# A change to a kernel

A Trainium2 kernel in raw Bass. Each change is traced through the code before it is run; then its result is given, and at the end why.

## The inputs

From the reference program:

~~~python
D_MODEL = 1024
BATCH = 1
SEQ = 256
DEPTH = 2
CHUNK = 64
PLE_DIM = 256
NORM_EPS = 1e-6
A_HEADS = 8
A_KV_HEADS = 2
A_GROUP = A_HEADS // A_KV_HEADS
A_HEAD_DIM = 64
A_WINDOW = 128
A_WINDOW_CHUNKS = A_WINDOW // CHUNK
ROPE_THETA = 10000.0
B_HEADS = 4
B_HEAD_DIM = 128
B_WIDTH = B_HEADS * B_HEAD_DIM
B_CONV = 4
C_WIDTH = 512
C_BLOCKS = 8
C_BLOCK_DIM = C_WIDTH // C_BLOCKS
C_CONV = 4
LRU_C = 8.0
PEER_HEADS = 8
PEER_NKEYS = 128
PEER_EXPERTS = PEER_NKEYS * PEER_NKEYS
PEER_QDIM = 256
PEER_HALF = PEER_QDIM // 2
PEER_TOPK = 16
PEER_TOKEN_BLOCK = 128
A_Q_DIM = A_HEADS * A_HEAD_DIM
A_KV_DIM = A_KV_HEADS * A_HEAD_DIM
IN_SIZES = (A_Q_DIM, A_KV_DIM, A_KV_DIM, 3 * B_WIDTH, B_HEADS, B_HEADS, B_WIDTH, C_WIDTH, C_WIDTH, D_MODEL, D_MODEL, D_MODEL)
IN_COLS = sum(IN_SIZES)
kernel_name = 'hybrid_swa_deltanet_rglru_peer_trunk'
~~~

The reference program's inputs, by name, type and shape:

~~~text
x: float32 [1, 256, 1024]
p: float32 [2, 1, 256, 256]
positions: int32 [1, 256]
norm_mix: float32 [2, 1024]
w_in: float32 [2, 1024, 6920]
attn_sinks: float32 [2, 8]
dn_conv: float32 [2, 4, 1536]
dn_a_log: float32 [2, 4]
dn_dt_bias: float32 [2, 4]
dn_norm: float32 [2, 128]
lru_conv_w: float32 [2, 4, 512]
lru_conv_b: float32 [2, 512]
lru_w_a: float32 [2, 8, 64, 64]
lru_b_a: float32 [2, 512]
lru_w_i: float32 [2, 8, 64, 64]
lru_b_i: float32 [2, 512]
lru_lambda: float32 [2, 512]
w_branch_a: float32 [2, 512, 1024]
w_branch_b: float32 [2, 512, 1024]
w_branch_c: float32 [2, 512, 1024]
w_out: float32 [2, 1024, 1024]
norm_ffn: float32 [2, 1024]
peer_w_q: float32 [2, 1024, 2048]
peer_sub_keys: float32 [2, 8, 2, 128, 128]
peer_u: float32 [2, 16384, 1024]
peer_v: float32 [2, 16384, 1024]
norm_ple: float32 [2, 1024]
ple_w_gate: float32 [2, 1024, 1024]
ple_w_proj: float32 [2, 256, 1024]
norm_final: float32 [1024]
~~~

## The kernel

This version passes the check below. Parts that the changes do not touch are left out, as marked.

~~~python
from contextlib import ExitStack
import numpy as np
import concourse.bass as bass
from concourse import mybir
D_MODEL, SEQ, DEPTH, CHUNK = 1024, 256, 2, 64
A_HEADS, A_KV, A_DH = 8, 2, 64
B_HEADS, B_DH, C_WIDTH = 4, 128, 512
PLE_DIM = 256
HEADS, NKEYS, TOPK = 8, 128, 16
EPS = 1e-6
ROPE_THETA = 10000.0
LRU_C = 8.0
P = 128
KT = D_MODEL // P
MT_ = SEQ // P
RING = 4
HIGHS = 2
STREAM = ([f"bqkv{i}" for i in range(6)] + ["aq0", "aq1", "akv", "cx0", "cx1", "bg0", "bg1"]
# ... lines 19 to 24 left out
NPAIR = len(STREAM)
assert NPAIR % RING == 0
AT = {name: n for n, name in enumerate(STREAM)}
# ... lines 28 to 30 left out
def split_units(pair, unit=0):
    return 2 * (pair - sum(w < pair for w in WHOLE)) + unit + 1
MOVING, _at = {}, 0
for _name, _n in [("norm1", 4), ("ya", 2), ("ob", 2), ("yc", 2), ("mix", 4), ("norm2", 4), ("coef", 64), ("norm3", 4)]:
    MOVING[_name] = _at
# ... lines 36 to 47 stand in the diff
                  ("ba", 4), ("bi", 4), ("lam", 4), ("dnorm", 1), ("sink", A_HEADS), ("alog", B_HEADS),
                  ("dt", B_HEADS), ("wba", KT * 8)]:
# ... lines 50 to 56 stand in the diff
    AX = mybir.AxisListType.X
    ADD, SUB, MUL, MAX = ALU.add, ALU.subtract, ALU.mult, ALU.max
    ctx = ExitStack()
    with ctx:
        start_of = {}
        def sb(name, shape, dt=f32):
            start_of[name] = (nc.sbuf_base + 31) // 32 * 32
            return ctx.enter_context(nc.sbuf_tensor(name, shape, dt))
        def over_(name, shape, dt, under, words=0):
            return nc.alloc_sbuf_tensor_at(name, shape, dt, offset=start_of[under] + 4 * words)
        ring = [sb(f"ring{i}", [P, 2048]) for i in range(RING)]
        low = [over_(f"low{i}", [P, 2048], f32r, f"ring{i}") for i in range(RING)]
        high = [sb(f"high{i}", [P, 2048], f32r) for i in range(HIGHS)]
        h = sb("h", [P, KT, SEQ])
        n = sb("n", [P, KT, SEQ])
        n_low = over_("n_low", [P, KT, SEQ], f32r, "n")
# ... lines 73 to 92 stand in the diff
        def area(at, *shape):
            size = int(np.prod(shape))
            v = big[:, at:at + size]
            if len(shape) == 2:
                v = v.rearrange("p (a b) -> p a b", a=shape[0])
            elif len(shape) == 3:
                v = v.rearrange("p (a b c) -> p a b c", a=shape[0], b=shape[1])
            return v
        def two(b):
            return bank[b][:, :].rearrange("p (u t) -> p u t", u=2)
        def four(b):
            return bank[b][:, :].rearrange("p (u t) -> p u t", u=4)
        ident, ones, tri = c("ident"), c("ones"), c("tri")
# ... lines 106 to 169 left out
        beta = tiny[:, 136:144].rearrange("p (m a) -> p m a", m=2)
        ag = tiny[:, 144:152].rearrange("p (m a) -> p m a", m=2)
        gs = tiny[:, 152:184].rearrange("p (m k a) -> p m k a", m=2, k=4)
        egs = tiny[:, 184:216].rearrange("p (m k a) -> p m k a", m=2, k=4)
# ... lines 174 to 199 stand in the diff
        trig = sem("trig")
        stored = sem("stored")
        stored_out = sem("stored_out")
        class Order:
            def __init__(self, engine, chain):
                self.engine, self.chain, self.n = engine, chain, 0
            def link(self, ins):
                self.n += 1
                ins.then_inc(self.chain, 1)
                self.engine.wait_ge(self.chain, self.n)
# ... lines 210 to 224 stand in the diff
                o.link(nc.vector.tensor_scalar(turns, turns, -12582912.0, None, ADD))
                step1 = 6.28125
                step2 = round((2 * np.pi - step1) * 2 ** 20) / 2 ** 20
                step3 = float(2 * np.pi - step1 - step2)
# ... lines 229 to 238 left out
                nc.vector.tensor_scalar(sin[:, :], sin[:, :], c("sign"), None, MUL).then_inc(setup2, 1)
# ... lines 240 to 249 left out
        with nc.Fori(0, DEPTH) as layer:
            with nc.Block() as block:
                @block.sync
                def _(sync):
# ... lines 254 to 259 stand in the diff
                    with sync.Fori(1, NPAIR // RING) as lap:
                        for i in range(RING):
                            sync.wait_ge(S["used"], (lap - 1) * (2 * RING) + 2 * (i + 1))
                            load(i, layer * NPAIR + lap * RING + i)
                @block.tensor
                def _(pe):
                    mmul = nc.tensor.matmul
                    def arrived(pair, lap=None):
                        i, k = pair % RING, 16 * (pair // RING + 1)
                        pe.wait_ge(slot[i], k if lap is None else lap * 16 + k)
                        return ring[i]
                    def parts(pair, unit, lap=None):
                        k = split_units(pair, unit)
                        pe.wait_ge(S["low_ready"], k if lap is None else lap * (2 * RING) + k)
                        return high[pair % HIGHS], low[pair % RING]
                    def moving(name, step=None):
                        pe.wait_ge(S["x_low"], MOVING[name] + step + 1)
                    def product(dst, w, at, x_high, x_low, first, final, loose=False):
                        w_high, w_low = w[0][:, at:at + P], w[1][:, at:at + P]
                        mmul(dst, w_high, x_high, start=first, stop=False, skip_group_check=loose)
                        mmul(dst, w_high, x_low, start=False, stop=False, skip_group_check=loose)
                        return mmul(dst, w_low, x_high, start=False, stop=final, skip_group_check=loose)
                    def norm_sums(k, b=6):
                        for t in range(KT):
                            if t % 2 == 0:
# ... lines 285 to 293 stand in the diff
                            for t in range(KT):
                                if fresh and not u and t % 2 == 0:
                                    moving(fresh, t // 2)
                                last = product(two(base + use % 2)[:, u, :], w, (u * KT + t) * P,
                                               n_high[:, t, :], n_low[:, t, :], t == 0, t == KT - 1)
                            last.then_inc(S["used"], 1)
                    use = iter(range(27))
# ... lines 301 to 315 left out
                    last.then_inc(S["ba_full"], 1)
                    for name in ("aq0", "aq1", "akv", "cx0"):
                        fill(name)
                    pe.wait_ge(S["pj_free"], 9)
                    for u in range(5):
                        last = mmul(two(4 + u // 2)[:, u % 2, :], c("rot"), z[:, 12 + u, :], start=True, stop=True)
                    last.then_inc(S["rot_full"], 1)
                    for m in range(MT_):
                        last = nc.tensor.transpose(bank[7][:, m * P:(m + 1) * P], z[:, 17, m * P:(m + 1) * P], ident)
                    last.then_inc(S["rot_full"], 1)
                    for name in ("cx1", "bg0", "bg1", "cy0"):
                        fill(name)
                    pe.wait_ge(S["roped"], 1)
                    pe.wait_ge(S["vtok_ready"], 1)
                    for m in range(MT_):
                        for hd in range(A_HEADS):
                            half_ = slice(64 * (hd // 4), 64 * (hd // 4) + 64)
# ... lines 333 to 336 left out
                        last.then_inc(S["scores_full"], 1)
                    fill("cy1")
                    pe.wait_ge(S["l2sq_ready"], 1)
                    pe.wait_ge(S["masked"], 6)
                    for b in range(4):
                        last = mmul(bank[2 + b][:, :], ones, l2[:, 2 * b:2 * b + 2, :], start=True, stop=True)
                    last.then_inc(S["l2_full"], 1)
                    fill("ga0")
                    pe.wait_ge(S["normed"], 1)
                    for hd in range(A_HEADS):
                        last = nc.tensor.transpose(four(6 + hd // 4)[:, hd % 4, :], sc0[:, hd, :], ident)
                    last.then_inc(S["pt_full"], 1)
                    pe.wait_ge(S["normed"], 2)
                    pe.wait_ge(S["l2_root"], 4)
# ... lines 351 to 365 left out
                    for m in range(MT_):
                        chunk = c("chunk")
# ... lines 368 to 435 left out
                    for ch in range(SEQ // CHUNK):
# ... lines 437 to 455 left out
                        last.then_inc(S["o_full"], 1)
                        if ch < 3:
                            for hd, at in heads(m):
                                last = mmul(bank[7][:, at], lo[rows, m, at], vn[rows, at], start=True, stop=True)
                            last.then_inc(S["s_full"], 1)
                        if ch == 0:
                            fill("gc3")
                    pe.wait_ge(S["xc_ready"], 1)
                    pe.wait_ge(S["o_ready"], 4)
# ... lines 465 to 468 left out
                    last.then_inc(S["used"], 2)
                    pe.wait_ge(S["osq_ready"], 1)
                    for k, b in enumerate((7, 2)):
                        last = mmul(bank[b][:, :], ones, osq[:, 2 * k:2 * k + 2, :], start=True, stop=True)
                    last.then_inc(S["osum_full"], 1)
                    y_parts = {"ya": (n_high[:, 0:4, :], n_low[:, 0:4, :]), "ob": (n_high[:, 4:8, :], n_low[:, 4:8, :]),
                               "yc": (yc_high, yc_low)}
                    for q, (name, y) in enumerate((("wa0", "ya"), ("wa1", "ya"), ("wb0", "ob"), ("wb1", "ob"),
                                                   ("wc0", "yc"), ("wc1", "yc"))):
                        moving(y, 1)
                        if q < 2:
                            pe.wait_ge(S["lru_gates"], 8)
                        else:
                            pe.wait_ge(S["br_read"], q - 1)
                        for u in range(2):
# ... lines 484 to 488 left out
                            last.then_inc(S["used"], 1)
                    pe.wait_ge(S["br_read"], 6)
                    for i, b in enumerate((7, 2, 3, 4)):
                        for u in range(2):
# ... lines 493 to 498 left out
                            last.then_inc(S["used"], 1)
# ... lines 500 to 503 left out
                    pe.wait_ge(S["pj_free"], 35)
                    for m in range(MT_):
                        for hs in range(16):
                            b = 2 + (4 * m + hs // 4) % 6
                            if m and hs == 8:
                                pe.wait_ge(S["sub_ready"], 2)
                            last = mmul(four(b)[:, hs % 4, :], qt[:, hs, m * P:(m + 1) * P],
                                        w[:, hs * P:(hs + 1) * P], start=True, stop=True)
# ... lines 512 to 518 stand in the diff
                    pe.wait_ge(S["sub_ready"], 8)
                    for m in range(MT_):
# ... lines 521 to 546 stand in the diff
                                last = product(two(2 + t // 2)[:, t % 2, :], w, (e * KT + t) * P,
                                               n_high[:, at, :], n_low[:, at, :],
# ... lines 549 to 560 stand in the diff
                            norm_sums(3, 2)
                        for k in range(2):
                            at = (t * 2 + k) * P
                            last = mmul(two(PLE_BANKS[t // 2])[:, t % 2, :], w[:, at:at + P], ple[:, k, :],
                                        start=k == 0, stop=k == 1)
                    last.then_inc(S["used"], 2)
# ... lines 567 to 569 left out
                def _(act):
                    A = nc.scalar.activation
                    o = Order(act, S["achain"])
                    def used(units, lap=None):
                        act.wait_ge(S["used"], units if lap is None else lap * (2 * RING) + units)
                    def split(pair, unit, lap=None):
                        if pair in WHOLE or pair >= NPAIR:
                            return
                        if not unit:
                            i, k = pair % RING, 16 * (pair // RING + 1)
                            act.wait_ge(slot[i], k if lap is None else lap * 16 + k)
                        if pair >= HIGHS:
                            used(2 * (pair - HIGHS) + unit + 1, lap)
                        cols = slice(unit * 1024, (unit + 1) * 1024)
                        A(high[pair % HIGHS][:, cols], ring[pair % RING][:, cols], ACT.Copy).then_inc(S["high_ready"], 1)
                    def empty(name, use, out_, func, lap=None, base=0):
                        pair = AT[name]
                        split(pair + HIGHS, 0, lap)
                        used(2 * (pair + 1), lap)
                        A(out_, two(base + use % 2), func).then_inc(S["pj_free"], 1)
                        split(pair + HIGHS, 1, lap)
                    def split_moving(dst, src):
                        A(dst, src, ACT.Copy).then_inc(S["x_high"], 1)
                    def split_n(k, i):
                        act.wait_ge(S["n_ready"], 4 * (k - 1) + i + 1)
                        split_moving(n_high[:, 2 * i:2 * i + 2, :], n[:, 2 * i:2 * i + 2, :])
                    use = iter(range(27))
# ... lines 597 to 600 left out
                    def square(k, i):
                        if k > 1:
                            act.wait_ge(S["h_new"], 4 * (k - 2) + i + 1)
                        A(sq[:, 2 * i:2 * i + 2, :], h[:, 2 * i:2 * i + 2, :], ACT.Square).then_inc(S["squares"], 1)
                    def root(k, b=6):
                        act.wait_ge(S["sums"], k)
                        A(rms, bank[b][:, 0:SEQ], ACT.Sqrt, scale=1.0 / D_MODEL, bias=eps[:, :]).then_inc(S["rms_ready"], 1)
# ... lines 608 to 618 left out
                    for i in range(6):
                        act.wait_ge(S["conv_ready"], i + 1)
# ... lines 621 to 686 left out
                    for k in range(4):
                        A(lt[:, k, :], lr[:, k, :], ACT.Tanh, scale=lrs[:, k:k + 1]).then_inc(S["tanh_ready"], 1)
                    act.wait_ge(S["osum_full"], 1)
                    for k, b in enumerate((7, 2)):
                        A(ors[:, 2 * k:2 * k + 2, :], two(b), ACT.Sqrt, scale=1.0 / B_DH, bias=eps[:, :])\
                            .then_inc(S["o_root"], 1)
                    act.wait_ge(S["tanh_ready"], 4)
                    A(lroot[:, :, :], lt[:, :, :], ACT.Sqrt).then_inc(S["lru_sqrt"], 1)
# ... lines 695 to 697 left out
                    act.wait_ge(S["yb_ready"], 1)
# ... lines 699 to 703 left out
                    act.wait_ge(S["yc_ready"], 1)
# ... lines 705 to 710 left out
                    for half_ in range(2):
                        split(wo0 + half_, 0)
                        split(wo0 + half_, 1)
                        act.wait_ge(S["br_read"], 5 + half_)
# ... lines 715 to 729 left out
                    act.wait_ge(S["sub_full"], 1)
                    for k in range(8):
                        if k == 4:
                            used(2 * (AT["keys"] + 1))
                        A(sub[:, k // 4, (k % 4) * 512:(k % 4 + 1) * 512], bank[2 + k % 6][:, :], ACT.Copy)\
                            .then_inc(S["sub_ready"], 1)
# ... lines 736 to 738 left out
                    def gelus(laps, done):
                        with act.Fori(0, laps) as lap:
                            for i in range(done, done + RING):
                                empty(f"u{i}", 35 + i, act_h[:, bass.ds(lap * (2 * RING) + 2 * i, 2), :],
                                      ACT.Gelu_apprx_tanh, lap)
                    gelus(6, 0)
                    act.wait_ge(S["exp_in"], 1)
                    A(picks[:, :, 2, :], picks[:, :, 2, :], ACT.Exp).then_inc(S["exp_out"], 1)
# ... lines 747 to 789 stand in the diff
                        square(3, i)
                    root(3, 2)
                    for i in range(4):
                        split_n(3, i)
                    split(AT["pg1"], 0)
# ... lines 795 to 798 left out
                def _(pool):
                    TT = nc.gpsimd.tensor_tensor
                    def lower(pair, lap=None):
                        for unit in range(2):
                            k = split_units(pair, unit)
                            pool.wait_ge(S["high_ready"], k if lap is None else lap * (2 * RING) + k)
                            cols = slice(unit * 1024, (unit + 1) * 1024)
                            TT(low[pair % RING][:, cols], ring[pair % RING][:, cols],
                               high[pair % HIGHS][:, cols].bitcast(f32), SUB).then_inc(S["low_ready"], 1)
                    def lower_all(first, end):
                        laps = (end - first) // RING
                        with pool.Fori(0, laps) as lap:
                            for i in range(RING):
                                lower(first + i, lap)
                        for pair in range(first + laps * RING, end):
# ... lines 814 to 827 stand in the diff
                    V = nc.vector
                    o = Order(dve, S["vchain"])
                    TS, TT, STT = V.tensor_scalar, V.tensor_tensor, V.scalar_tensor_tensor
                    def over(ap, count):
                        return ap.unsqueeze(1).to_broadcast([P, count, ap.shape[1]])
                    def along(ap, count):
                        return ap.unsqueeze(2).to_broadcast([P, ap.shape[1], count])
                    def used(name):
                        dve.wait_ge(S["used"], 2 * (AT[name] + 1))
                    def lower(name, step, dst, src, high_):
                        dve.wait_ge(S["x_high"], MOVING[name] + step + 1)
                        TT(dst, src, high_.bitcast(f32), SUB).then_inc(S["x_low"], 1)
# ... lines 840 to 842 left out
                    def normalise(k, weight):
                        dve.wait_ge(S["rms_ready"], k)
                        o.link(V.reciprocal(rstd, rms))
                        for i in range(4):
                            for t in (2 * i, 2 * i + 1):
                                last = STT(n[:, t, :], h[:, t, :], s(weight)[:, t:t + 1], rstd, MUL, MUL)
                            last.then_inc(S["n_ready"], 1)
                        for i in range(4):
                            lower_n(f"norm{k}", i)
                    def conv(dst, src, w, bias=None):
                        units = range(len(src))
                        for u in units:
                            last = TS(dst[u], src[u], w[u][3], None, MUL) if bias is None else \
                                TS(dst[u], src[u], w[u][3], bias[u], MUL, ADD)
                        for tap in (2, 1, 0):
                            o.link(last)
                            back = 3 - tap
# ... lines 860 to 866 stand in the diff
                        us = (2 * i, 2 * i + 1)
                        w = s("bconv")
                        conv([cv[:, u, :] for u in us], [z[:, u, :] for u in us],
                             [[w[:, 4 * u + k:4 * u + k + 1] for k in range(4)] for u in us]).then_inc(S["conv_ready"], 1)
                    dve.wait_ge(S["ba_full"], 1)
# ... lines 872 to 875 left out
                    STT(sa, sp, -1.0, sp, MUL, MAX).then_inc(S["sp_in"], 1)
                    dve.wait_ge(S["sp_exp"], 3)
# ... lines 878 to 892 left out
                    last.then_inc(S["alpha_ready"], 1)
                    dve.wait_ge(S["rot_full"], 1)
# ... lines 895 to 898 left out
                    TT(qk[:, :, :], qk[:, :, :], ropet[:, :, :], ADD).then_inc(S["roped"], 1)
                    scale = float(A_DH) ** -0.5
                    dve.wait_ge(S["scores_full"], 1)
                    for b in range(2):
                        STT(sc0[:, 4 * b:4 * b + 4, :], four(2 + b), scale, over(c("mask0"), 4), MUL, ADD)\
                            .then_inc(S["masked"], 1)
                    dve.wait_ge(S["scores_full"], 2)
                    for b in range(4):
                        STT(sc1[:, 2 * b:2 * b + 2, :], two(4 + b), scale, over(c("mask1"), 2), MUL, ADD)\
                            .then_inc(S["masked"], 1)
                    dve.wait_ge(S["masked"], 6)
# ... lines 910 to 913 left out
                    TT(esink, over(s("sink"), 2), mx, SUB).then_inc(S["rowmax_ready"], 1)
                    dve.wait_ge(S["exps_ready"], 17)
                    o.link(TT(den, den, esink, ADD))
                    o.link(V.reciprocal(den, den))
                    TT(sc0[:, :, :], sc0[:, :, :], along(den[:, 0, :], P), MUL).then_inc(S["normed"], 1)
                    TT(sc1[:, :, :], sc1[:, :, :], along(den[:, 1, :], SEQ), MUL).then_inc(S["normed"], 1)
                    dve.wait_ge(S["l2_root"], 4)
                    o.link(V.reciprocal(l2[:, :, :], l2[:, :, :]))
                    dve.wait_ge(S["silu_ready"], 4)
                    STT(cv[:, 0:4, :], cv[:, 0:4, :], float(B_DH) ** -0.5, l2[:, 0:4, :], MUL, MUL)
                    TT(cv[:, 4:8, :], cv[:, 4:8, :], l2[:, 4:8, :], MUL).then_inc(S["qkn_ready"], 1)
                    dve.wait_ge(S["pv_full"], 1)
# ... lines 926 to 1000 left out
                        V.tensor_copy(vn[rows, :], bank[3 + ch % 2][rows, :]).then_inc(S["vn_ready"], 1)
# ... lines 1002 to 1039 left out
                    for q, name in enumerate(("wa0", "wa1", "wb0", "wb1", "wc0", "wc1")):
                        used(name)
                        for k in range(2):
                            t = 4 * (q % 2) + 2 * k
                            gate = z[:, 30 + 8 * (q // 2) + t:32 + 8 * (q // 2) + t, :]
# ... lines 1045 to 1057 left out
                    for i, bk in enumerate((7, 2, 3, 4)):
                        used(f"wo{i}")
                        TT(h[:, 2 * i:2 * i + 2, :], h[:, 2 * i:2 * i + 2, :], two(bk), ADD).then_inc(S["h_new"], 1)
# ... lines 1061 to 1078 left out
                    dve.wait_ge(S["sub_ready"], 8)
                    iota16 = c("iota")[:, 0:TOPK]
                    shape4 = [P, HEADS, TOPK, TOPK]
                    for m in range(MT_):
# ... lines 1083 to 1091 left out
                        keys_ = topf[:, m, :].rearrange("p (h s k) -> p h s k", s=2, k=TOPK)
# ... lines 1093 to 1103 left out
                        gate = picks[:, m, 2, :].rearrange("p (h k) -> p h k", k=TOPK)
# ... lines 1105 to 1107 left out
                    last.then_inc(S["exp_in"], 1)
                    dve.wait_ge(S["exp_out"], 1)
                    for m in range(MT_):
                        gate = picks[:, m, 2, :].rearrange("p (h k) -> p h k", k=TOPK)
                        o.link(V.tensor_reduce(gsum[:, m, :], gate, AX, ADD))
                        o.link(V.reciprocal(gsum[:, m, :], gsum[:, m, :]))
                        TT(gate, gate, along(gsum[:, m, :], TOPK), MUL).then_inc(S["picks_ready"], 1)
                    dve.wait_ge(S["tr_full"], 1)
                    for m in range(MT_):
# ... lines 1117 to 1142 stand in the diff
                        t = slice(2 * (i % 4), 2 * (i % 4) + 2)
# ... lines 1144 to 1152 stand in the diff
                    normalise(3, "n_ple")
                    used("pp")
                    for i in range(4):
                        dve.wait_ge(S["pj_free"], 100 + i)
                        o.link(TT(mixt, two(PLE_BANKS[i]), z[:, 2 * i:2 * i + 2, :], MUL))
                        last = TT(h[:, 2 * i:2 * i + 2, :], h[:, 2 * i:2 * i + 2, :], mixt, ADD)
                        last.then_inc(S["h_new"], 1)
                        dve.wait_ge(S["h_new"], 9 + i)
            nc.all_engine_barrier(sems_to_clear=layer_sems)
        with nc.Block() as block:
            @block.scalar
            def _(act):
                nc.scalar.activation(sq[:, :, :], h[:, :, :], ACT.Square).then_inc(S["squares"], 1)
                act.wait_ge(S["sums"], 1)
                nc.scalar.activation(rms, bank[2][:, 0:SEQ], ACT.Sqrt, scale=1.0 / D_MODEL, bias=eps[:, :])\
                    .then_inc(S["rms_ready"], 1)
            @block.tensor
            def _(pe):
                pe.wait_ge(S["squares"], 1)
                for t in range(KT):
                    last = nc.tensor.matmul(bank[2][:, 0:SEQ], ones, sq[:, t, :], start=t == 0, stop=t == KT - 1)
                last.then_inc(S["sums"], 1)
            @block.vector
            def _(dve):
                dve.wait_ge(S["rms_ready"], 1)
                nc.vector.reciprocal(rstd, rms).then_inc(S["rstd_ready"], 1)
                dve.wait_ge(S["rstd_ready"], 1)
                for t in range(KT):
                    nc.vector.scalar_tensor_tensor(n[:, t, :], h[:, t, :], c("final")[:, t:t + 1], rstd, MUL, MUL)\
                        .then_inc(S["n_ready"], 1)
            @block.sync
            def _(sync):
                for half_ in range(2):
                    sync.wait_ge(S["n_ready"], 4 * half_ + 4)
                    sync.dma_start(out[:, 4 * half_:4 * half_ + 4, :], n[:, 4 * half_:4 * half_ + 4, :])\
                        .then_inc(stored_out, 16)
                sync.wait_ge(stored_out, 32)
def constants():
    p = np.arange(P)
# ... lines 1192 to 1201 stand in the diff
    put("blk", same)
    put("chunk", np.repeat(chunk[:, None] == np.arange(2)[None, :], P, axis=1))
    levels = []
    for level in range(6):
        size = 1 << level
        levels.append((p[:, None] // (2 * size) == p[None, :] // (2 * size))
                      & (p[:, None] // size % 2 == 0) & (p[None, :] // size % 2 == 1))
    put("level", np.concatenate(levels, 1))
    half = A_DH // 2
    partner = p // A_DH * A_DH + (p + half) % A_DH
    put("rot", p[:, None] == partner[None, :])
    for m, name in enumerate(("mask0", "mask1")):
        q, k = (m * P + p)[:, None] // CHUNK, np.arange((m + 1) * P)[None, :] // CHUNK
        put(name, np.where((k == q) | (k == q - 1), 0.0, -1e30))
# ... lines 1216 to 1222 stand in the diff
def pairs(u):
    return u.reshape(-1, 2, P, 1024).transpose(0, 2, 1, 3).reshape(-1, P, 2048)
def lay_out(x, p, positions, norm_mix, w_in, attn_sinks, dn_conv, dn_a_log, dn_dt_bias, dn_norm, lru_conv_w,
# ... lines 1226 to 1232 stand in the diff
    stream = np.empty((DEPTH * NPAIR, P, 2048), np.float32)
    small = np.zeros((DEPTH, P, NSMALL), np.float32)
    for l in range(DEPTH):
        aq, ak, av, bqkv, bbeta, balpha, bgate, cx, cy, ga, gb, gc = np.split(w_in[l], np.cumsum(sizes)[:-1], axis=1)
        base = l * NPAIR
# ... lines 1238 to 1274 left out
    return {
        "stream": stream,
        "small": small,
        "p": np.ascontiguousarray(p[:, 0].transpose(0, 2, 1).reshape(DEPTH, 2, P, SEQ).transpose(0, 2, 1, 3)),
# ... lines 1279 to 1284 stand in the diff
    from concourse.bass_utils import run_bass_kernel_spmd as _run
    arrays = lay_out(**{k: np.asarray(v) for k, v in inputs.items()})
    nc = _bacc.Bacc("TRN2", target_bir_lowering=False, num_devices=1, dynamic_dma_scratch_size=1024)
# ... lines 1288 to 1294 stand in the diff
~~~

## The check

Each version is built for the chip and then run in the instruction-level simulator with its race detector on. The run must end, and the outputs must be finite and agree with the reference within bounds. A version can fail by a data race, a semaphore race, a deadlock, NaN or inf, wrong values, a read of memory that it has not written, or a refusal by the build. The simulator fills memory that was never written with NaN and refuses most reads of bytes that still belong to an earlier tile.

## Change 1, to the kernel above

~~~diff
--- before.py
+++ after.py
@@ -36,12 +36,17 @@
     _at += _n
 CONST = {}
 _at = 0
-for _name, _n in [("ident", P), ("ones", P), ("tri", P), ("blk", P), ("chunk", 2 * P), ("level", 6 * P),
-                  ("rot", P), ("mask0", P), ("mask1", 2 * P), ("iota", P), ("freq", 1), ("sign", 1),
-                  ("final", KT)]:
+for _name, _n in [("ident", P), ("ones", P), ("iota", P), ("freq", 1), ("sign", 1), ("final", KT)]:
     CONST[_name] = (_at, _at + _n)
     _at += _n
 NCONST = _at
+MIXC = {}
+_at = 0
+for _name, _n in [("tri", P), ("blk", P), ("chunk", 2 * P), ("level", 6 * P), ("rot", P), ("mask0", P),
+                  ("mask1", 2 * P)]:
+    MIXC[_name] = (_at, _at + _n)
+    _at += _n
+NMIXC = _at
 SMALL = {}
 _at = 0
 for _name, _n in [("n_mix", KT), ("n_ffn", KT), ("n_ple", KT), ("bconv", 48), ("cconv", 16), ("cbias", 4),
@@ -50,7 +55,7 @@
     SMALL[_name] = (_at, _at + _n)
     _at += _n
 NSMALL = _at
-def build_trunk(nc, stream, small_in, p_in, x_in, pos_in, const_in, out):
+def build_trunk(nc, stream, small_in, p_in, x_in, pos_in, const_in, mixc_in, out):
     f32, f32r, i32, u32 = mybir.dt.float32, mybir.dt.float32r, mybir.dt.int32, mybir.dt.uint32
     ALU = mybir.AluOpType
     ACT = mybir.ActivationFunctionType
@@ -73,20 +78,19 @@
         n_high = sb("n_high", [P, KT, SEQ], f32r)
         big = sb("big", [P, 32768])
         const = sb("const", [P, NCONST])
+        mixc = sb("mixc", [P, NMIXC])
         small = sb("small", [P, NSMALL])
         ple = sb("ple", [P, 2, SEQ])
         cos = sb("cos", [P, SEQ])
         sin = sb("sin", [P, SEQ])
         tiny = sb("tiny", [P, 320])
         eps = sb("eps", [P, 1])
-        hot1 = over_("hot1", [P, 16, P], f32, "n_high")
-        hot2 = over_("hot2", [P, 16, P], f32, "n")
         picks_ = sb("picks", [P, 6, P])
         route = sb("route", [P, 3, SEQ])
         bank = [ctx.enter_context(nc.psum_tensor(f"bank{i}", [P, 512], f32)) for i in range(8)]
         def c(name):
-            a, b = CONST[name]
-            return const[:, a:b]
+            a, b = CONST[name] if name in CONST else MIXC[name]
+            return (const if name in CONST else mixc)[:, a:b]
         def s(name):
             a, b = SMALL[name]
             return small[:, a:b]
@@ -174,26 +178,30 @@
         bg_ = tiny[:, 216:224].rearrange("p (m a) -> p m a", m=2)
         nea = tiny[:, 224:228]
         lrs = tiny[:, 228:232]
+        HALF = NKEYS // 2
         GROUPS = SEQ // 4
-        GATE_BANKS = (6, 7, 0, 1)
+        hot1 = [mixc[:, b * 768:b * 768 + 512].rearrange("p (k i) -> p k i", k=4) for b in range(2)]
+        hot2 = [mixc[:, b * 768 + 512:(b + 1) * 768].rearrange("p (k j) -> p k j", k=4) for b in range(2)]
+        assert 2 * 768 <= NMIXC
         PLE_BANKS = (6, 7, 0, 1)
         def sem(name):
             return ctx.enter_context(nc.semaphore(name))
         slot = [sem(f"slot{i}") for i in range(RING)]
         names = """
-            small_in used low_ready x_low squares sums pj_free ba_full rot_full roped vtok_ready
-            scores_full l2sq_ready masked l2_full normed pt_full l2_root pt_ready pv_full alpha_ready
-            g_full ya_ready gcb_full bb_full qkn_ready g_dif kk_full dec_exp qk_full level_ready m_ready
-            x_full x_ready qkd_ready p_full silu_ready tok_full tok_ready w_full w_ready qg_ready s_ready
-            vn_full o_ready vn_ready o_full s_full xc_ready osq_ready osum_full lru_gates br_read
-            sub_ready sub_full picks_ready tr_full hot1_ready hot2_ready coef_ready gates_full achain
-            high_ready x_high n_ready h_new rms_ready conv_ready sp_in sp_exp rowmax_ready exps_ready
-            g_exp dif_ready tanh_ready o_root lru_sqrt yb_ready yc_ready exp_in exp_out route_ready
-            distance ones_ready vchain rstd_ready""".split()
+            small_in used low_ready x_low squares sums hot_ready gates_full pj_free ba_full rot_full
+            roped vtok_ready scores_full l2sq_ready masked l2_full normed pt_full l2_root pt_ready
+            pv_full alpha_ready g_full ya_ready gcb_full bb_full qkn_ready g_dif kk_full dec_exp qk_full
+            level_ready m_ready x_full x_ready qkd_ready p_full silu_ready tok_full tok_ready w_full
+            w_ready qg_ready s_ready vn_full o_ready vn_ready o_full s_full xc_ready osq_ready osum_full
+            lru_gates br_read sub_ready sub_full picks_ready tr_full achain high_ready x_high n_ready
+            h_new rms_ready conv_ready sp_in sp_exp rowmax_ready exps_ready g_exp dif_ready tanh_ready
+            o_root lru_sqrt yb_ready yc_ready exp_in exp_out coef_ready vchain route_ready ones_ready
+            rstd_ready""".split()
         S = {name: sem(name) for name in names}
         layer_sems = range(slot[0].num, S[names[-1]].num + 1)
         assert len(layer_sems) == RING + len(names)
         io = sem("io")
+        x_ready0 = sem("x_ready0")
         setup = sem("setup")
         setup2 = sem("setup2")
         angle = sem("angle")
@@ -210,15 +218,15 @@
         with nc.Block() as block:
             @block.sync
             def _(sync):
+                sync.dma_start(area(0, 256).bitcast(i32), pos_in.partition_broadcast(P)).then_inc(io, 16)
                 sync.dma_start(const[:, :], const_in).then_inc(io, 16)
-                sync.dma_start(h[:, :, :], x_in).then_inc(io, 16)
-                sync.dma_start(area(0, 256).bitcast(i32), pos_in.partition_broadcast(P)).then_inc(io, 16)
-                sync.wait_ge(io, 48)
+                sync.dma_start(h[:, :, :], x_in).then_inc(x_ready0, 16)
+                sync.wait_ge(x_ready0, 16)
             @block.vector
             def _(dve):
                 o = Order(dve, setup)
                 ang, turns, rest, cosr = area(256, 256), area(512, 256), area(768, 256), area(1024, 256)
-                dve.wait_ge(io, 48)
+                dve.wait_ge(io, 32)
                 o.link(nc.vector.tensor_copy(turns, area(0, 256).bitcast(i32)))
                 o.link(nc.vector.tensor_scalar(ang, turns, c("freq"), None, MUL))
                 o.link(nc.vector.tensor_scalar(turns, ang, float(1 / (2 * np.pi)), 12582912.0, MUL, ADD))
@@ -254,6 +262,7 @@
                     def load(i, pair):
                         sync.dma_start(ring[i][:, :], stream[pair]).then_inc(slot[i], 16)
                     sync.dma_start(small[:, :], small_in[layer]).then_inc(S["small_in"], 16)
+                    sync.dma_start(mixc[:, :], mixc_in).then_inc(S["small_in"], 16)
                     sync.dma_start(ple[:, :, :], p_in[layer]).then_inc(S["small_in"], 16)
                     for i in range(RING):
                         load(i, layer * NPAIR + i)
@@ -285,9 +294,17 @@
                                 pe.wait_ge(S["squares"], 4 * (k - 1) + t // 2 + 1)
                             last = mmul(bank[b][:, 0:SEQ], ones, sq[:, t, :], start=t == 0, stop=t == KT - 1)
                         last.then_inc(S["sums"], 1)
-                    def project(name, use, lap=None, fresh=None, base=0):
+                    def gates(b, group):
+                        pe.wait_ge(S["hot_ready"], group + 1)
+                        for k in range(4):
+                            last = mmul(bank[6 + b][:, k * HALF:(k + 1) * HALF], hot1[b][:, k, :], hot2[b][:, k, :],
+                                        start=True, stop=True)
+                        last.then_inc(S["gates_full"], 1)
+                    def project(name, use, lap=None, fresh=None, base=0, group=None):
                         pair = AT[name]
                         for u in range(2):
+                            if group is not None:
+                                gates(u, group + u)
                             w = parts(pair, u, lap)
                             if use >= 2 and not u:
                                 pe.wait_ge(S["pj_free"], use - 1 if lap is None else lap * RING + (use - 1))
@@ -512,7 +529,7 @@
                         if m == 0:
                             last.then_inc(S["sub_full"], 1)
                     last.then_inc(S["used"], 2)
-                    with pe.Fori(0, 64 // RING) as lap:
+                    with pe.Fori(0, 7) as lap:
                         for i in range(RING):
                             project(f"u{i}", 35 + i, lap)
                     pe.wait_ge(S["picks_ready"], 2)
@@ -521,26 +538,19 @@
                         for k in range(3):
                             last = nc.tensor.transpose(four(6 + m)[:, k, :], picks[:, m, k, :], ident)
                     last.then_inc(S["tr_full"], 1)
-                    pe.wait_ge(S["pj_free"], 99)
-                    def gates(g, at, after=None):
-                        pe.wait_ge(S["hot1_ready"], at + 1)
-                        pe.wait_ge(S["hot2_ready"], at + 1)
-                        if after is not None:
-                            pe.wait_ge(S["coef_ready"], after)
-                        for k in range(4):
-                            last = mmul(four(GATE_BANKS[g])[:, k, :], hot1[:, 4 * g + k, :], hot2[:, 4 * g + k, :],
-                                        start=True, stop=True)
-                        last.then_inc(S["gates_full"], 1)
-                    for g in range(4):
-                        gates(g, g)
-                    with pe.Fori(0, GROUPS // 4 - 1) as it:
-                        for g in range(4):
-                            gates(g, it * 4 + (4 + g), it * 4 + (g + 1))
-                    def values(pair, lap=None, first=False, final=False):
-                        v = pair - AT["v0"]
+                    for i in range(28, 32):
+                        project(f"u{i}", 35 + i)
+                    with pe.Fori(0, 8) as lap:
+                        for i in range(RING):
+                            project(f"u{32 + i}", 67 + i, lap, group=lap * (2 * RING) + 2 * i)
+                    def values(v, lap=None, first=False, final=False, group=None):
+                        pair = AT["v0"] + v
                         k = MOVING["coef"] + v + 1
-                        pe.wait_ge(S["x_low"], k if lap is None else lap * RING + k)
                         for e in range(2):
+                            if group is not None:
+                                gates(e, group + e)
+                            if not e:
+                                pe.wait_ge(S["x_low"], k if lap is None else lap * RING + k)
                             w = parts(pair, e, lap)
                             at = 2 * (v % 4) + e
                             for t in range(KT):
@@ -549,12 +559,15 @@
                                                first and not e and t % 2 == 0, final and e == 1, loose=True)
                             last.then_inc(S["used"], 1)
                     for v in range(4):
-                        values(AT["v0"] + v, first=not v)
-                    with pe.Fori(0, 64 // RING - 2) as lap:
+                        values(v, first=not v, group=GROUPS + 2 * v)
+                    with pe.Fori(0, 7) as lap:
                         for v in range(4, 8):
-                            values(AT["v0"] + v, lap)
+                            values(v, lap, group=lap * (2 * RING) + (GROUPS + 2 * v))
+                    with pe.Fori(0, 7) as lap:
+                        for v in range(32, 36):
+                            values(v, lap)
                     for v in range(60, 64):
-                        values(AT["v0"] + v, final=v == 63)
+                        values(v, final=v == 63)
                     w = arrived(AT["pp"])
                     for t in range(KT):
                         if t == KT // 2:
@@ -747,43 +760,33 @@
                     gelus(2, 24)
                     act.wait_ge(S["picks_ready"], 2)
                     gelus(8, 32)
-                    act.wait_ge(S["route_ready"], 1)
-                    def distances(g, token):
-                        for k in range(4):
-                            last = A(hot2[:, 4 * g + k, :], c("iota"), ACT.Square, scale=-1.0,
-                                     bias=route[:, 1, bass.ds(token + k, 1)])
-                        last.then_inc(S["distance"], 1)
-                    def second(g, group):
-                        act.wait_ge(S["distance"], group + 1)
-                        four_ = hot2[:, 4 * g:4 * g + 4, :]
-                        A(four_, four_, ACT.Relu, scale=-1.0, bias=ones[:, 0:1]).then_inc(S["hot2_ready"], 1)
-                    for g in range(4):
-                        distances(g, 4 * g)
-                        if g:
-                            second(g - 1, g - 1)
-                    with act.Fori(0, GROUPS // 4 - 1) as it:
-                        for g in range(4):
-                            act.wait_ge(S["gates_full"], it * 4 + (g + 1))
-                            distances(g, it * 16 + (16 + 4 * g))
-                            second((g + 3) % 4, it * 4 + (g + 3))
-                    second(3, GROUPS - 1)
                     act.wait_ge(S["coef_ready"], GROUPS)
                     def coefs(i, lap=None):
                         src = act_h[:, 2 * i:2 * i + 2, :] if lap is None else \
                             act_h[:, bass.ds(lap * (2 * RING) + 2 * i, 2), :]
                         at = 2 * (i % 4)
                         split_moving(n_high[:, at:at + 2, :], src)
+                    def coefs_and_v(i, lap=None):
+                        split(AT["v0"] + i, 0, lap)
+                        coefs(i, lap)
+                        split(AT["v0"] + i, 1, lap)
                     for i in range(2):
                         coefs(i)
-                    with act.Fori(0, 60 // RING) as lap:
+                    with act.Fori(0, 7) as lap:
                         for i in range(2, 6):
-                            split(AT["v0"] + i, 0, lap)
-                            coefs(i, lap)
-                            split(AT["v0"] + i, 1, lap)
+                            coefs_and_v(i, lap)
+                    for i in range(30, 32):
+                        coefs_and_v(i)
+                    split(AT["v32"], 0)
+                    split(AT["v32"], 1)
+                    act.wait_ge(S["coef_ready"], 2 * GROUPS)
+                    coefs(32)
+                    coefs_and_v(33)
+                    with act.Fori(0, 7) as lap:
+                        for i in range(34, 38):
+                            coefs_and_v(i, lap)
                     for i in range(62, 64):
-                        split(AT["v0"] + i, 0)
-                        coefs(i)
-                        split(AT["v0"] + i, 1)
+                        coefs_and_v(i)
                     split(AT["pg0"], 0)
                     split(AT["pg0"], 1)
                     for i in range(4):
@@ -814,14 +817,7 @@
                             lower(pair)
                     lower_all(0, AT["lru"])
                     lower_all(AT["lru"] + 1, AT["keys"])
-                    lower_all(AT["u0"], AT["v0"] + HIGHS)
-                    with pool.Fori(0, GROUPS // 4) as it:
-                        for g in range(4):
-                            pool.wait_ge(S["ones_ready"], it * 4 + (g + 1))
-                            hot = hot1[:, 4 * g:4 * g + 4, :]
-                            gate = route[:, 2, bass.ds(it * 16 + 4 * g, 4)].unsqueeze(2).to_broadcast([P, 4, P])
-                            TT(hot, hot, gate, MUL).then_inc(S["hot1_ready"], 1)
-                    lower_all(AT["v0"] + HIGHS, AT["pp"])
+                    lower_all(AT["u0"], AT["pp"])
                     lower_all(AT["pg0"], NPAIR)
                 @block.vector
                 def _(dve):
@@ -860,7 +856,7 @@
                             for u in units:
                                 last = STT(dst[u][:, back:], src[u][:, :SEQ - back], w[u][tap], dst[u][:, back:], MUL, ADD)
                         return last
-                    dve.wait_ge(S["small_in"], 32)
+                    dve.wait_ge(S["small_in"], 48)
                     normalise(1, "n_mix")
                     for i in range(6):
                         dve.wait_ge(S["pj_free"], i + 1)
@@ -1117,26 +1113,30 @@
                         last = V.tensor_copy(route[:, :, m * P:(m + 1) * P], four(6 + m)[:, 0:3, :])
                     last.then_inc(S["route_ready"], 1)
                     dve.wait_ge(S["route_ready"], 1)
-                    dve.wait_ge(S["pj_free"], 99)
                     by_token = act_h[:, :, :].rearrange("p j t -> p t j")
-                    def first(g, token):
-                        keys_ = route[:, 0, bass.ds(token, 4)].unsqueeze(2).to_broadcast([P, 4, P])
-                        TT(hot1[:, 4 * g:4 * g + 4, :], keys_, over(c("iota"), 4), ALU.is_equal)\
-                            .then_inc(S["ones_ready"], 1)
-                    def coefficients(g, group):
+                    iota = c("iota")
+                    def key(k, token, count):
+                        return route[:, k, bass.ds(token, 4)].unsqueeze(2).to_broadcast([P, 4, count])
+                    def hot(b, half_, group, token):
+                        TT(hot1[b], key(0, token, P), over(iota, 4), ALU.is_equal).then_inc(S["ones_ready"], 1)
+                        TT(hot2[b], key(1, token, HALF), over(iota[:, half_ * HALF:(half_ + 1) * HALF], 4), ALU.is_equal)
+                        dve.wait_ge(S["ones_ready"], group + 1)
+                        TT(hot1[b], hot1[b], key(2, token, P), MUL).then_inc(S["hot_ready"], 1)
+                    def coefficients(b, half_, group, token):
                         dve.wait_ge(S["gates_full"], group + 1)
-                        acts = by_token[:, bass.ds(group * 4, 4), :]
-                        TT(acts, four(GATE_BANKS[g]), acts, MUL).then_inc(S["coef_ready"], 1)
-                    for g in range(3):
-                        first(g, 4 * g)
-                    with dve.Fori(0, GROUPS // 4 - 1) as it:
-                        for g in range(4):
-                            coefficients(g, it * 4 + g)
-                            first((g + 3) % 4, it * 16 + 4 * (g + 3))
-                    for g in range(4):
-                        coefficients(g, GROUPS - 4 + g)
-                        if g == 0:
-                            first(3, SEQ - 4)
+                        acts = by_token[:, bass.ds(token, 4), half_ * HALF:(half_ + 1) * HALF]
+                        TT(acts, bank[6 + b][:, 0:4 * HALF].rearrange("p (k j) -> p k j", k=4), acts, MUL)\
+                            .then_inc(S["coef_ready"], 1)
+                    for b in range(2):
+                        hot(b, 0, b, 4 * b)
+                    dve.wait_ge(S["pj_free"], 67)
+                    with dve.Fori(0, GROUPS // 2 - 1) as it:
+                        for b in range(2):
+                            coefficients(b, 0, it * 2 + b, it * 8 + 4 * b)
+                            hot(b, 0, it * 2 + (2 + b), it * 8 + (8 + 4 * b))
+                    for b in range(2):
+                        coefficients(b, 0, GROUPS - 2 + b, SEQ - 8 + 4 * b)
+                        hot(b, 1, GROUPS + b, 4 * b)
                     def coef_low(i, lap=None):
                         src = act_h[:, 2 * i:2 * i + 2, :] if lap is None else \
                             act_h[:, bass.ds(lap * (2 * RING) + 2 * i, 2), :]
@@ -1144,9 +1144,31 @@
                         k = MOVING["coef"] + i + 1
                         dve.wait_ge(S["x_high"], k if lap is None else lap * RING + k)
                         TT(n_low[:, t, :], src, n_high[:, t, :].bitcast(f32), SUB).then_inc(S["x_low"], 1)
-                    with dve.Fori(0, 64 // RING) as lap:
+                    for i in range(2):
+                        coef_low(i)
+                    dve.wait_ge(S["pj_free"], 99)
+                    with dve.Fori(0, 7) as lap:
                         for i in range(4):
+                            for b in range(2):
+                                g = 2 * i + b
+                                coefficients(b, 1, lap * 8 + (GROUPS + g), lap * 32 + 4 * g)
+                                hot(b, 1, lap * 8 + (GROUPS + g + 2), lap * 32 + (4 * g + 8))
+                            coef_low(i + 2, lap)
+                    for i in range(4):
+                        for b in range(2):
+                            g = 56 + 2 * i + b
+                            coefficients(b, 1, GROUPS + g, 4 * g)
+                            if g + 2 < GROUPS:
+                                hot(b, 1, GROUPS + g + 2, 4 * g + 8)
+                        if i < 2:
+                            coef_low(30 + i)
+                    for i in range(32, 34):
+                        coef_low(i)
+                    with dve.Fori(0, 7) as lap:
+                        for i in range(34, 38):
                             coef_low(i, lap)
+                    for i in range(62, 64):
+                        coef_low(i)
                     used("v63")
                     for i in range(4):
                         TT(h[:, 2 * i:2 * i + 2, :], h[:, 2 * i:2 * i + 2, :], two(2 + i), ADD).then_inc(S["h_new"], 1)
@@ -1192,10 +1214,10 @@
     f = np.float32
     chunk = p // CHUNK
     same = chunk[:, None] == chunk[None, :]
-    out = np.zeros((P, NCONST), f)
+    out, mixc = np.zeros((P, NCONST), f), np.zeros((P, NMIXC), f)
     def put(name, value):
-        a, b = CONST[name]
-        out[:, a:b] = value
+        a, b = CONST[name] if name in CONST else MIXC[name]
+        (out if name in CONST else mixc)[:, a:b] = value
     put("ident", np.eye(P))
     put("ones", 1.0)
     put("tri", same & (p[:, None] <= p[None, :]))
@@ -1216,7 +1238,7 @@
     put("iota", p[None, :])
     put("freq", (ROPE_THETA ** (-np.arange(half, dtype=f) / f(half))).astype(f)[p % half][:, None])
     put("sign", np.where(p % A_DH < half, -1.0, 1.0)[:, None])
-    return out
+    return out, mixc
 def units(w):
     k, m = w.shape
     return w.reshape(k // P, P, m // P, P).transpose(2, 1, 0, 3)
@@ -1226,7 +1248,7 @@
             lru_conv_b, lru_w_a, lru_b_a, lru_w_i, lru_b_i, lru_lambda, w_branch_a, w_branch_b, w_branch_c,
             w_out, norm_ffn, peer_w_q, peer_sub_keys, peer_u, peer_v, norm_ple, ple_w_gate, ple_w_proj,
             norm_final):
-    const = constants()
+    const, mixc = constants()
     const[:, slice(*CONST["final"])] = norm_final.reshape(KT, P).T
     order = np.concatenate([np.arange(hd * A_DH, (hd + 1) * A_DH) for i in range(4) for hd in (i, 4 + i)])
     sizes = [512, 128, 128, 1536, 4, 4, 512, 512, 512, 1024, 1024, 1024]
@@ -1279,6 +1301,7 @@
         "x": np.ascontiguousarray(x[0].T.reshape(KT, P, SEQ).transpose(1, 0, 2)),
         "positions": np.ascontiguousarray(positions[0]),
         "const": const,
+        "mixc": mixc,
     }
 def kernel(**inputs):
     import concourse.bacc as _bacc
@@ -1288,7 +1311,8 @@
     aps = {name: nc.dram_tensor(f"in_{name}", a.shape, mybir.dt.from_np(a.dtype), kind="ExternalInput").ap()
            for name, a in arrays.items()}
     out = nc.dram_tensor("out", (P, KT, SEQ), mybir.dt.float32, kind="ExternalOutput").ap()
-    build_trunk(nc, aps["stream"], aps["small"], aps["p"], aps["x"], aps["positions"], aps["const"], out)
+    build_trunk(nc, aps["stream"], aps["small"], aps["p"], aps["x"], aps["positions"], aps["const"],
+                aps["mixc"], out)
     r = _run(nc, [{f"in_{k}": v for k, v in arrays.items()}], core_ids=[0])
     got = r.results[0]["out"]
     return np.ascontiguousarray(got.transpose(2, 1, 0).reshape(1, SEQ, D_MODEL))
~~~

### Trace

1. Hunks in order.
 - CONST keeps ident, ones, iota, freq, sign, final. MIXC takes the rest.
 - `mixc` tile added. `hot1`/`hot2` overlays on `n_high`/`n` dropped, and `c()` picks a tile.
 - `hot1[b]`, `hot2[b]` become views of `mixc`, and HALF = 64.
 - Semaphores: `hot_ready` in, `hot1_ready`, `hot2_ready`, `distance` out, `x_ready0` added.
 - Setup: positions and const on `io` (32), x on `x_ready0`.
 - A mixc load joins `small_in`, now 48.
 - PE: `gates` on banks 6 and 7, inside `project` for u32–u63 and `values` for v0–v31.
 - ACT: distances removed, coefs in two halves. Pool: the multiply is removed.
 - DVE: wait 48, then `hot`, `coefficients`, `coef_low` interleaved.
 - Host: a second constant array and argument.

2. Space. Before, const was 2186 words = 8744 B, padded to 8768. Now const is 128·3+1+1+8 = 394 words = 1576 B, padded to 1600, and mixc is 1792 words = 7168 B. The sum is 8768, so later tiles start where they did. The hot views need 1536 ≤ 1792 words. No growth.

3. Setup: can `wait_ge(io, 32)` pass early? Only two DMAs increment `io`, so 32 needs both in full. `h` is covered by sync's `wait_ge(x_ready0, 16)` before the block ends. Lines 240–249 are left out, so another `io` wait cannot be seen. `x_ready0` is created after the layer range, whose assert counts RING + len(names) contiguous semaphores. The name list lost three and gained one, and every name printed in use is present.

4. mixc load. Three DMAs share `small_in`, and DVE waits for 48, the full total, so no partial count passes. PE reads `rot` and `tri` without waiting on `small_in`, but PE first needs `x_low` for norm1, which DVE increments only in `normalise`, behind that wait. In layer 1 the reload of mixc follows `all_engine_barrier`. Other waits on `small_in` in left-out lines are not visible.

5. Does `hot` overwrite constants still needed? The first `hot` follows `route_ready`, hence `tr_full`, which PE raises after all its mixer matmuls. DVE's mask reads are earlier in its own queue. Afterwards only ident, ones, iota and final are named, all in `const`. The next use of mixc comes after the reload.

6. PE u counts. Seven laps give u0–u27; then transposes, then u28–u31. For u28 use = 63 and the wait is `pj_free` 62; the old loop at lap 7 gave 28+34 = 62. For u32 lap 0: 66; lap 7, i = 3: 28+69 = 97 for use 98, right. Parity 67+i matches ACT's bank. Transposes now run before the last u's into banks 6 and 7; the kept `wait_ge(S["sub_ready"], 8)` covers earlier ACT reads. Does the picks wait deadlock? ACT runs 24 gelus, then Exp, and only then `gelus(2, 24)`. `picks_ready` depends on `exp_out`, which needs no more than u23. No cycle.

7. Group numbers. u32+i at lap l: 8l+2i+u, from 0 to 63. v0–3: 64–71. Lap loop v4–7: 72 up to 48+64+14+1 = 127. Then v32–59 in seven laps and v60–63. DVE half 0: hot 0, 1; 31 trips of two coefficients, groups 0–61, tokens 0–244, hot 2–63; then 62, 63 at tokens 248, 252 and hot 64, 65. Half 1: seven laps of eight, 64–119, hot up to 121; tail g = 56–63, hot for g+2 < 64, so up to 127. The counts match PE exactly.

8. Bank 6+b reuse: PE waits only for `hot_ready`, group+1, not `coef_ready`. Is the DVE read of group g done before PE writes g+2? `hot` for g+2 is issued after `coefficients` for g on DVE. The Trainium skill's VectorE page says the next op does not start until the pipe empties (a held-back exception exists), and its TensorE page calls DVE strict FIFO. Moreover the MUL carrying `hot_ready` sits behind two TTs and a wait on `ones_ready` from the first of them, which itself comes after the coefficient op. Hence the increment comes later than the bank read. It also follows the `hot2` write immediately in front of it.

9. Same-engine read after write on `hot1`: `dve.wait_ge(S["ones_ready"], group + 1)` stands between is_equal and MUL. `ones_ready` rises once per hot, so group 0 waits 1 and group 127 waits 128. Overwriting `hot1[b]` while PE reads g: `coefficients` waited for `gates_full` g+1, raised on the last matmul of g.

10. Activations. Half 0 touches j 0–63, from u0–u31, and `pj_free` 67 = 35+32. ACT meanwhile writes j ≥ 64, disjoint. Half 1 waits for 99. The gate output is [128, 4·64], read as [P,4,64] against `acts` [P,4,64]: shapes agree. One PSUM input only. Second keys compare against iota 0–63, then 64–127, as the columns need.

11. ACT coefs. After `coef_ready` 64: 0, 1; laps 2–29; 30, 31; v32 split; wait 128; 32, 33; laps 34–61; 62, 63. Splits: v0, v1 came with u62, u63; v2–31, v32, v33–63, each once and in order. `coef_low`: 0, 1; 2–29; 30, 31; 32, 33; 34–61; 62, 63. `x_high` numbers agree. Coefs 0–31 read j < 64 while DVE changes j ≥ 64.

12. Cycle in the second half? At DVE step s, coefficients 64+2s, 65+2s need PE at v(s) e=0 and e=1, requiring `x_low` s, made two steps earlier. `coef_low(s+2)` needs ACT's coefs(s+2), behind `used` for v(s) unit 0. Step 0: PE has hot 64, 65 and x_low 0, so v0 runs. Step 28: v28 needs x_low 28, made at step 26. Coefs(32) needs coef_ready 128, which needs v31's gates; x_low 31 was made at step 29. No loop closes.

13. Overwriting `n_high`: coefs(i) follows split unit 0, `used` of v(i-2) unit 0, so v(i-4) is finished. Coefs(32) follows v30 in full. `n_low` writes follow `x_high`. Coefs(0) follows the u63 gelu, so PE no longer reads norm2 values.

14. Pool: `lower_all(u0, pp)` is 128 pairs, 32 laps, with no WHOLE pair between if the stream is u then v. PLE writes bank 6 after v63, whose x_low follows coef_ready 128, so DVE's reads have ended.

15. Weighing. No printed line fails. The riskiest new access is PE's rewrite of banks 6 and 7 guarded only by `hot_ready`; the `ones_ready` wait after `coefficients` in DVE order closes it. Remaining doubt lies in left-out waits on `io` or `small_in`. The forecast is a pass.

Verdict before the run: it passes the check (chance of passing: 86 in 100).

### Result

The version passed the check.

## Why change 1 passed

A near version deadlocked:

~~~text
DeadlockException: Deadlock detected!
simulate(): machine quiescent with 11 timeline(s) still parked — deadlock:
  Core 0: ACT waits for DVE, DVE waits for ACT.
  The program has branches, so an instruction said to be still to come may never run.
  Core 0: ACT is stuck at I-5811 (Activation, kernel.py:605): coef_ready (Sem183) is 126 and must be >= 128. DVE I-6888 (TensorTensor, kernel.py:1128) adds 1 on each pass of its loop, and DVE is stuck in that loop at I-7334; 19 more instructions would add to it.
[cut]
~~~

From that version to this one:

~~~diff
--- before.py
+++ after.py
@@ -1161,5 +1161,8 @@
                             if g + 2 < GROUPS:
                                 hot(b, 1, GROUPS + g + 2, 4 * g + 8)
-                        coef_low(28 + i + 2)
+                        if i < 2:
+                            coef_low(30 + i)
+                    for i in range(32, 34):
+                        coef_low(i)
                     with dve.Fori(0, 7) as lap:
                         for i in range(34, 38):
~~~

The easiest place to break is the handover at experts v32. ACT runs `act.wait_ge(S["coef_ready"], 2 * GROUPS)`, that is 128, before `coefs(32)`. DVE's `coef_low(32)` waits for the `x_high` increment of that same `coefs(32)`. DVE must therefore issue all 128 `coefficients` before `coef_low(32)`.

In the tail, trip i handles g = 56+2i and 57+2i. `if i < 2: coef_low(30 + i)` allows only 30 and 31 there, whose ACT copies precede the wait for 128. `for i in range(32, 34): coef_low(i)` comes after the last coefficients.

The near version called `coef_low(28 + i + 2)` on all four trips. At i = 2 it had finished g = 60 and 61, so `coef_ready` was 64 + 62 = 126, and then asked for `coef_low(32)`. The message agrees: ACT stuck with `coef_ready` "126 and must be >= 128", and ACT and DVE waiting for each other. That DVE's stop is the `x_high` wait in `coef_low(32)` is likely, since the printed part does not name its semaphore. The rule comes from the code: an engine stops at an unmet wait and cannot reach its own later increments.

The trace in hindsight. The forecast was right. Step 12, with step 11's order, decided it: coefs 32 needs 128, and x_low 31 is made at step 29, before the last coefficients. It did not single out `if i < 2`. Step 8 misstates the VectorE page with "a held-back exception exists": the page says that an op that is not held starts earlier. The step's `ones_ready` and queue-order argument remains; the simulator accepts it, and no chip was run. Step 15 named the bank rewrite as riskiest, while the near run failed at the 128 wait. Steps 3, 4, 5 and 14 rested partly on left-out lines; the pass settles those doubts for the simulator. The other counts recompute correctly.

To carry over. When a pipelined loop runs ahead by two steps and another engine has a one-time wait for a full count, check that no trip asks for that engine's later work before this engine has made its last increment toward the count.
